# A change to a kernel

A Trainium2 kernel in Tile. Each change is traced through the code before it is run; then its result is given, and at the end why.

## The inputs

From the reference program:

~~~python
D_MODEL = 1024
BATCH = 1
SEQ = 256
DEPTH = 1
N_MEM = 256
NORM_EPS = 1e-6
NEG_INF = -1e30
RWKV_HEADS = 8
RWKV_HEAD_DIM = 64
RWKV_WIDTH = RWKV_HEADS * RWKV_HEAD_DIM
DECAY_LORA = 64
ICLR_LORA = 64
GATE_LORA = 128
RWKV_COLS = 3 * RWKV_WIDTH + DECAY_LORA + ICLR_LORA + GATE_LORA
RWKV_SPLITS = [RWKV_WIDTH, 2 * RWKV_WIDTH, 3 * RWKV_WIDTH, 3 * RWKV_WIDTH + DECAY_LORA, 3 * RWKV_WIDTH + DECAY_LORA + ICLR_LORA]
LN_X_EPS = 64e-5
KK_EPS = 1e-12
MOBA_HEADS = 8
MOBA_HEAD_DIM = 64
MOBA_WIDTH = MOBA_HEADS * MOBA_HEAD_DIM
MOBA_BLOCK = 256
MOBA_TOP_BLOCKS = 3
Q_CHUNK = 64
REL_BUCKETS = 32
REL_MAX_DISTANCE = 4096
N_BRANCHES = 2
IN_COLS = RWKV_COLS + 3 * MOBA_WIDTH + N_BRANCHES * D_MODEL
XATTN_HEADS = 4
XATTN_HEAD_DIM = 128
XATTN_WIDTH = XATTN_HEADS * XATTN_HEAD_DIM
N_GROUPS = 4
EXPERTS_PER_GROUP = 8
N_EXPERTS = N_GROUPS * EXPERTS_PER_GROUP
TOP_K_EXPERTS = 2
D_EXPERT = 512
MOE_BLOCK = 128
DEPTH_2 = 2
N_RET_HEADS = 4
RET_HEAD_DIM = 128
CHUNK = 128
def setup_inputs(seed=0):
    out = dict(first_inputs(seed))
    for name, value in second_inputs(seed + 1).items():
        if name != "x":
            out[name + "_2"] = value
    return out
def setup_inputs(seed=0):
    import zlib
    import numpy as np
    out = dict(_drawn_inputs(seed))
    spreads = {}
    factors = {'mem_norm': 3.395,
     'k_k': 2.808,
     'ln_x_w': 2.684,
     'norm_xattn': 3.407,
     'ret_norm_g_2': 2.804,
     'conv_b_pw1_2': 8.0,
     'conv_b_dw_2': 6.048,
     'conv_ln_b_2': 25.699,
     'conv_b_pw2_2': 7.709,
     'norm_ffn': 2.99,
     'pool_scale_2': 2.913,
     'conv_ln_g_2': 2.824}
    for name, (base, spread) in spreads.items():
        noise = np.random.default_rng([zlib.crc32(name.encode()), seed]).standard_normal(out[name].shape)
        drawn = base * np.exp(spread * noise) if base else spread * noise
        out[name] = jnp.asarray(drawn.astype(out[name].dtype))
    for name, factor in factors.items():
        out[name] = (out[name] * factor).astype(out[name].dtype)
    return out
~~~

## The kernel

This version passes the check below. Parts that the changes do not touch are left out, as marked.

~~~python
from contextlib import ExitStack
import numpy as np
import concourse.bass as bass
from concourse import mybir
F32 = mybir.dt.float32
DVE, ACT, POOL, PE, SP = (getattr(mybir.EngineType, n) for n in ("DVE", "Activation", "Pool", "PE", "SP"))
F32R = mybir.dt.float32r
I32 = mybir.dt.int32
AF = mybir.ActivationFunctionType
OP = mybir.AluOpType
AX = mybir.AxisListType
PSUM = bass.MemoryType.PSUM
# ... lines 13 to 24 left out
    out, at = {}, 0
# ... lines 26 to 37 left out
def constants():
# ... lines 39 to 46 left out
    same = (p[:, None] // 64) == (p[None, :] // 64)
    half = same & (p[:, None] % 64 < 32)
# ... lines 49 to 61 left out
    put("low", np.tile(np.arange(32) - 1000, (128, 1)))
# ... lines 63 to 77 left out
        for tt in range(2):
# ... lines 79 to 125 left out
class Block:
    def __init__(self, ctx, tc, ins, out, probe=None):
        self.tc, self.nc, self.i, self.out, self.probe = tc, tc.nc, ins, out, probe
        pool = lambda n, b, **k: ctx.enter_context(tc.tile_pool(name=n, bufs=b, reuse_waits="tile", **k))
        self.one = pool("one", 1)
        self.places, self.at, self.loads, self.los = [], 0, [], []
# ... lines 132 to 145 left out
    def bank(self, name="ps", p=None):
        return (p or self.pw).tile([128, 512], F32, name=name, tag="w")
    def c(self, name):
        a, b = CST[name]
        return self.cst[:, a:b] if a < KEPT else self.cst1[:, a - KEPT:b - KEPT]
# ... lines 151 to 162 left out
    def row(self, ap, n=1024, name="row"):
# ... lines 164 to 171 left out
    def rsqrt(self, out, x):
# ... lines 173 to 177 left out
        if x.shape[-1] <= 2:
            half = self.small(2, name="rx")[:, 0:x.shape[-1]]
# ... lines 180 to 188 left out
        for _ in range(3):
# ... lines 190 to 192 left out
    def piece(self, of=None):
# ... lines 194 to 198 left out
        self.at = (self.at + 1) % len(self.places)
# ... lines 200 to 205 left out
        self.at = 0
# ... lines 207 to 210 left out
        self.at = 0
# ... lines 212 to 221 left out
    def load(self, src, of=None):
# ... lines 223 to 227 left out
    def load_run(self, src, k, cuts=1):
        raw = self.piece()
        src = src.rearrange("(p k) c -> p (k c)", k=k)
        n = src.shape[1] // cuts
        for a in range(cuts):
            self.loads.append(self.nc.sync.dma_start(out=raw[:, a * n:(a + 1) * n], in_=src[:, a * n:(a + 1) * n]))
        return raw[:, 0:cuts * n].rearrange("p (k c) -> p k c", k=k)
# ... lines 235 to 246 left out
    def halves(self, k0, raw, shared=False, by=None):
# ... lines 248 to 251 left out
        for k in range(0, a, step):
            hi, lo = [self.hl.tile([128, step, b], F32R, name=m, tag="hl") for m in ("whi", "wlo")]
# ... lines 254 to 258 left out
    def weights2(self, src):
# ... lines 260 to 262 left out
        for j in range(2):
            hi, lo = [self.hl.tile([128, 4, 256], F32R, name=m, tag="hl") for m in ("whi", "wlo")]
            part = raw[:, :, j * 256:(j + 1) * 256]
# ... lines 266 to 271 left out
        self.nc.vector.tensor_tensor(lo, psum, hi.bitcast(F32), op=OP.subtract)
    def transpose_split(self, src, hi, lo):
        nc = self.nc
        for tt in range(2):
# ... lines 276 to 278 left out
        ps = self.bank("tr").rearrange("p (b t) -> p b t", b=4)
        for b in range(4):
            self.nc.tensor.transpose(ps[:, b], src[:, b * 128:(b + 1) * 128], self.c("ident"))
        s = slice(tt * 128, (tt + 1) * 128)
        self.split(ps, hi[:, :, s], lo[:, :, s])
    def squares(self, x, out):
        nc = self.nc
        for c in range(2):
            for tt in range(2):
                xs = x[:, tt, c * 512:(c + 1) * 512]
# ... lines 289 to 304 left out
    def scaled(self, x, rs, g, out):
        for tt in range(2):
            self.nc.vector.scalar_tensor_tensor(out[:, tt], x[:, tt], rs[:, tt:tt + 1], g, op0=OP.mult,
                                                op1=OP.mult)
    def operands(self, name="h", room=None, low=None):
# ... lines 310 to 320 left out
    def warm(self, n, src):
        ps = self.bank("warm")
        for _ in range(n):
            self.nc.tensor.matmul(ps[:, 0:128], lhsT=src, rhs=src, start=True, stop=True)
    def along(self, rs, out=None):
        ps = self.bank("along")
        for tt in range(2):
# ... lines 328 to 332 left out
    def out_cols(self, w, h, ps, first=True, last=True):
        nc = self.nc
        hi, lo = h
        for i, (k0, whi, wlo) in enumerate(w):
            nk = whi.shape[1]
            for cb in range(ps.shape[1]):
                s = slice(cb * 128, (cb + 1) * 128)
                for k in range(nk):
                    f = first and i == 0 and k == 0 and cb == 0
                    l = last and i == len(w) - 1 and k == nk - 1 and cb == ps.shape[1] - 1
                    nc.tensor.matmul(ps[:, cb], lhsT=whi[:, k, s], rhs=hi[:, k0 + k], start=f, stop=False)
                    nc.tensor.matmul(ps[:, cb], lhsT=whi[:, k, s], rhs=lo[:, k0 + k], start=False, stop=False)
                    nc.tensor.matmul(ps[:, cb], lhsT=wlo[:, k, s], rhs=hi[:, k0 + k], start=False, stop=l)
# ... lines 346 to 351 left out
    def out_rows(self, w, h, ps, first=True, last=True, cols=slice(None), shared=False, tokens=(0, 1)):
        nc = self.nc
        hi, lo = h
# ... lines 355 to 364 left out
    def wcols(self, name, j, n=256, **how):
        return self.weights(self.i[name][:, j * n:(j + 1) * n].rearrange("(k p) c -> p k c", p=128), **how)
    def wpiece(self, name, j, n=256):
        return self.load(self.i[name][:, j * n:(j + 1) * n].rearrange("(k p) c -> p k c", p=128))
    def start(self):
# ... lines 370 to 380 left out
        hi, lo = h
# ... lines 382 to 388 left out
        ps = self.bank("u", self.pm).rearrange("p (a t) -> p a t", a=2)
        def scale(tt, c):
# ... lines 391 to 397 left out
                nc.tensor.transpose(t[:, b], xn[:, tt, at:at + 128], self.c("ident"))
# ... lines 399 to 401 left out
        def low(t, tt, c):
# ... lines 403 to 415 left out
        with self.tc.manual_schedule(engines={DVE, ACT, POOL, PE}):
# ... lines 417 to 455 left out
    def shift(self, j, h, dst, ps=None):
# ... lines 457 to 466 left out
    def rwkv(self, h):
# ... lines 468 to 475 left out
        gs = self.gs.tile([128, 256], F32, name="gs")
# ... lines 477 to 488 left out
        for tt in range(2):
# ... lines 490 to 529 left out
        ps = self.bank("ksum")
        hsum = c("hsum").rearrange("p (b h) -> p b h", b=4)
        for tt in range(2):
# ... lines 533 to 602 left out
                    nc.tensor.transpose(ps[:, b * 128:(b + 1) * 128], src[:, b, tt * 128:(tt + 1) * 128], c("ident"))
# ... lines 604 to 606 left out
        for tt in range(2):
# ... lines 608 to 615 left out
        ps = self.bank("bon")
        for tt in range(2):
# ... lines 618 to 629 left out
        for ch in range(4):
            tt, c2 = divmod(ch, 2)
            r = slice(c2 * 64, c2 * 64 + 64)
            if c2 == 0:
                py = self.bank("y", self.py).rearrange("p (h d) -> p h d", h=8)
# ... lines 635 to 681 left out
        for tt in range(2):
# ... lines 683 to 699 left out
            pg = self.bank("g")
# ... lines 701 to 706 left out
    def inverse_a(self, ab):
# ... lines 708 to 715 left out
        halves = full.rearrange("(x c) r -> c x r", c=2)[:, :, 0:4096].rearrange("c x (s t) -> c s x t", s=64)
# ... lines 717 to 744 left out
    def inverse_b(self, ab):
        nc, c = self.nc, self.c
        abx = ab.rearrange("p a h e t -> p (a h) e t")
        dt, dn = self.d16
# ... lines 749 to 761 left out
        ps = product(lambda g: diag(abx[:, :, 0], g), lambda g: rows(dn, g), range(4))
        nc.vector.tensor_tensor(v1, ps, c("lev")[:, None].to_broadcast([128, 16, 32]), op=OP.mult)
        pn = product(lambda g: rows(dt, g), lambda g: rows(v1, g), (0, 2))
        pd = product(lambda g: rows(v1, g), lambda g: rows(dt, g), range(4))
        for g in (0, 2):
            nc.vector.tensor_tensor(rows(dn, g), rows(pn, g), rows(dn, g), op=OP.add)
        ps = product(lambda g: abx[g * 32:(g + 1) * 32, :, 0, 32:64], lambda g: rows(dn, g), (0, 2), 1)
# ... lines 769 to 772 left out
        ps = product(lambda g: rows(z, g), lambda g: diag(inv, g), (1, 3), -1)
# ... lines 774 to 776 left out
    def softmax(self, ps, n, scale, bias):
# ... lines 778 to 781 left out
        else:
            nc.vector.scalar_tensor_tensor(lg, ps, scale, bias, op0=OP.mult, op1=OP.add)
            src, scale = lg, 1.0
# ... lines 785 to 798 left out
        ps = self.bank("q").rearrange("p (a t) -> p a t", a=2)
# ... lines 800 to 803 left out
        ps = self.bank("k").rearrange("p (a t) -> p a t", a=2)
# ... lines 805 to 809 left out
        ps = self.bank("v").rearrange("p (a c) -> p a c", a=2)
# ... lines 811 to 820 left out
        for tt in range(2):
# ... lines 822 to 825 left out
        for tt in range(2):
# ... lines 827 to 848 left out
        ps = self.bank("gt").rearrange("p (a t) -> p a t", a=2)
# ... lines 850 to 858 left out
    def merge(self, oa, sa, sb):
        hi, lo = self.operands("mg", self.tx)
# ... lines 861 to 872 left out
    def add_rows(self, name, h, order=1, banks=None, made=None):
        nc = self.nc
        for j in range(2):
# ... lines 876 to 878 left out
            for tt in range(2):
                xs = self.x[:, tt, j * 512:(j + 1) * 512]
                nc.vector.tensor_tensor(xs, xs, ps[tt], op=OP.add)
    def rows_but_last(self, name, h, order=1, made=None, onto=None):
        ps = onto or [[self.bank("r", self.py) for _ in range(2)] for _ in range(2)]
# ... lines 884 to 890 left out
    def enter(self, g, now, then, *rooms):
        nc, x = self.nc, self.x
        products, py, early = self.left
        of = self.load(now)
# ... lines 895 to 899 left out
        half = lambda c: slice(c * 512, (c + 1) * 512)
        place = lambda c, tt: (slice(None), slice(4 * c, 4 * c + 4), slice(tt * 128, tt * 128 + 128))
        turned = {}
        def add(c, tt):
            xs = x[:, tt, half(c)]
            nc.vector.tensor_tensor(xs, xs, py[c][tt], op=OP.add)
            return nc.vector.tensor_tensor(xg[:, tt, half(c)], xs, g[:, half(c)], op=OP.mult).ins
        def turn(c, tt):
            t = turned[c, tt] = self.bank("tr").rearrange("p (b t) -> p b t", b=4)
            for b in range(4):
                at = c * 512 + b * 128
                nc.tensor.transpose(t[:, b], xg[:, tt, at:at + 128], self.c("ident"))
            nc.scalar.activation(h[0][place(c, tt)], t, AF.Copy)
        def low(c, tt):
            nc.vector.tensor_tensor(h[1][place(c, tt)], turned[c, tt], h[0][place(c, tt)].bitcast(F32), op=OP.subtract)
        first = lambda *part: self.part_cols(w, h, ps, *part)
        def square(c, tt):
            sq = self.sq.tile([128, 512], F32, name="sq", tag=f"sq{tt}")
            out, xs = ss[:, 2 * c + tt:2 * c + tt + 1], x[:, tt, half(c)]
# ... lines 919 to 922 left out
        with self.tc.manual_schedule(engines={PE, ACT, DVE, POOL}):
# ... lines 924 to 968 left out
    def cross(self):
        nc, i, c = self.nc, self.i, self.c
        self.marks = [self.loads[n].ins for n in (-6, -4)]
        last, end = self.los[-3].ins, self.los[-1].ins
# ... lines 973 to 979 left out
        half = lambda j: slice(j * 512, (j + 1) * 512)
# ... lines 981 to 989 left out
                nc.tensor.transpose(t[:, b], src[:, tt, j * 512 + b * 128:j * 512 + b * 128 + 128], c("ident"))
# ... lines 991 to 993 left out
        def low(t, to, *at):
            nc.vector.tensor_tensor(to[1][place(*at)], t, to[0][place(*at)].bitcast(F32), op=OP.subtract)
        with self.tc.manual_schedule(engines={PE, ACT, DVE, POOL}):
# ... lines 997 to 1030 left out
            for j in range(2):
                for part in ((0, 0), (0, 1), (1, 0)):
                    self.part_cols(v, h, pq, j, *part)
            nc.scalar.activation(kT[:, 0:2], pm, AF.Copy)
# ... lines 1035 to 1037 left out
        self.out_cols(self.wcols("w_q_x", 1), h, pq[1])
# ... lines 1039 to 1044 left out
        def scores(j):
            for tt in range(2):
                ps = self.bank("xs", self.py).rearrange("p (h k) -> p h k", h=2)
# ... lines 1048 to 1051 left out
        def values(j, w, ps, n):
            self.out_rows(w[n:n + 1], hm, [ps[:, 0], ps[:, 1]], first=not n, last=bool(n), shared=True)
            if n:
                nc.scalar.activation(vm[:, :, j * 256:(j + 1) * 256], ps, AF.Copy)
        def turn(j):
            pT = self.mid(name="xpT").rearrange("p (h m q) -> p h m q", h=2, m=2)
            turned.append(pT)
            for tt in range(2):
                p = probs[2 * j + tt]
                pt = self.bank("xT", self.py)
                for hh in range(2):
                    for mt in range(2):
                        nc.tensor.transpose(pt[:, (hh * 2 + mt) * 128:(hh * 2 + mt + 1) * 128],
                                            p[:, hh, mt * 128:(mt + 1) * 128], c("ident"))
                pv = pt.rearrange("p (h k q) -> p h k q", h=2, k=2)
                nc.scalar.activation(pT[:, :, :, tt * 128:(tt + 1) * 128], pv, AF.Copy)
# ... lines 1068 to 1076 left out
        with self.tc.manual_schedule(engines={PE}):
            self.out_cols(self.wcols("w_kv_x", 1), hm, pm)
            nc.scalar.activation(kT[:, 2:4], pm, AF.Copy)
            scores(0)
            pv = [self.bank("mv").rearrange("p (a c) -> p a c", a=2) for _ in range(2)]
            w = self.wcols("w_kv_x", 2)
# ... lines 1083 to 1085 left out
            turn(0)
            w = self.wcols("w_kv_x", 3)
# ... lines 1088 to 1090 left out
            turn(1)
        return (o[:, 0], o[:, 1]), lambda: attend(1)
    def choose(self, o, attend):
        nc, i = self.nc, self.i
        wh = self.mid(dt=F32R, name="wr")
        both = self.sq.tile([128, 512], F32, name="gr", tag="sq0")[:, 0:296]
        gc, wr = both[:, 0:8], both[:, 8:296]
        nc.gpsimd.dma_start(out=both, in_=i["vec"][:, VEC["norm_ffn"][0]:VEC["router"][1]])
        self.pos = self.rt.tile([128, T], I32, name="pos")
# ... lines 1100 to 1102 left out
        nc.scalar.activation(wh[:, :, 0], wr, AF.Copy)
        nc.gpsimd.tensor_tensor(wh[:, :, 1], wr, wh[:, :, 0].bitcast(F32), op=OP.subtract)
# ... lines 1105 to 1107 left out
        for j in range(2):
            with self.tc.issue_after(self.marks[j]):
# ... lines 1110 to 1114 left out
        ps = [[self.bank("r", self.py) for _ in range(2)] for _ in range(2)]
        def halves(j, k):
            hi, lo = [self.hl.tile([128, 2, 512], F32R, name=m, tag="hl") for m in ("whi", "wlo")]
            nc.scalar.activation(hi, raw[j][:, k:k + 2], AF.Copy)
            nc.vector.tensor_tensor(lo, raw[j][:, k:k + 2], hi.bitcast(F32), op=OP.subtract)
            return [(k, hi, lo)]
        def gained(j, tt):
            s = slice(j * 512, (j + 1) * 512)
            nc.vector.tensor_tensor(self.x[:, tt, s], self.x[:, tt, s], ps[j][tt], op=OP.add)
            turn = lambda a: a.rearrange("q (p k) -> q k p", k=4)
            nc.gpsimd.tensor_tensor(xn[:, tt, s].rearrange("q (k p) -> q k p", k=4), turn(self.x[:, tt, s]), turn(g[:, s]),
                                    op=OP.mult)
        def turned(j, tt):
            t = self.bank("tr").rearrange("p (b t) -> p b t", b=4)
            for b in range(4):
                at = j * 512 + b * 128
                nc.tensor.transpose(t[:, b], self.x[:, tt, at:at + 128], self.c("ident"))
            nc.scalar.activation(h[0][:, 4 * j:4 * j + 4, tt * 128:(tt + 1) * 128], t, AF.Copy)
            return t
        def low(t, j, tt):
            to = (slice(None), slice(4 * j, 4 * j + 4), slice(tt * 128, (tt + 1) * 128))
            nc.vector.tensor_tensor(h[1][to], t, h[0][to].bitcast(F32), op=OP.subtract)
# ... lines 1137 to 1146 left out
        with self.tc.manual_schedule(engines={PE, ACT, DVE}):
            w = [halves(j, 0) for j in range(2)]
# ... lines 1149 to 1151 left out
            w = halves(0, 2)
            self.out_rows(w, o, ps[0], first=False)
            w = halves(1, 2)
# ... lines 1155 to 1159 left out
            for tt in range(2):
                low(t[tt], 0, tt)
# ... lines 1162 to 1164 left out
            low(t[0], 1, 0)
# ... lines 1166 to 1168 left out
            low(t[1], 1, 1)
# ... lines 1170 to 1177 left out
    def route(self):
        nc, c = self.nc, self.c
        pl, ss = self.logits, self.ss
        rooms = [[self.room, 0], [self.rt.tile([128, 200], F32, name="chosen"), 0]]
        self.py_banks = [[self.bank(f"y{tt}{h}", self.py) for h in range(2)] for tt in range(2)]
# ... lines 1183 to 1190 left out
        tt_, ts_, stt = nc.vector.tensor_tensor, nc.vector.tensor_scalar, nc.vector.scalar_tensor_tensor
        bc = lambda a, n: a.unsqueeze(2).to_broadcast([128, 2, n])
        rs = take(2, keep=True)
        self.lasting_rs = rs
# ... lines 1195 to 1204 stand in the diff
        def first(x, n, low, what=OP.is_equal):
            mx, at, ix, mk = take(2), take(2, n), take(2), take(2, n)
            nc.vector.tensor_reduce(mx, x, axis=AX.X, op=OP.max)
            for a in range(2):
                stt(at[:, a], x[:, a], mx[:, a:a + 1], low, op0=OP.is_equal, op1=OP.mult)
            nc.vector.tensor_reduce(ix, at, axis=AX.X, op=OP.min)
            tt_(mk, low[:, None].to_broadcast([128, 2, n]), bc(ix, n), op=what)
            return mx, mk
        gm, others = first(gl, 4, c("low")[:, 0:4], OP.not_equal)
# ... lines 1214 to 1216 left out
                el[:, a].rearrange("p (g e) -> p g e", g=4), op0=OP.mult, op1=OP.add)
        v1, m1 = first(le, 32, c("low"))
        stt(le, m1, -2e30, le, op0=OP.mult, op1=OP.add)
# ... lines 1220 to 1230 stand in the diff
        def rest():
            ms = self.small(2, name="ms")
            tt_(ms, ss[:, 0], ss[:, 1], op=OP.add)
# ... lines 1234 to 1236 left out
            tt_(ge, gl, bc(gm, 4), op=OP.subtract)
# ... lines 1238 to 1241 left out
            tt_(p2, v2, v1, op=OP.subtract)
# ... lines 1243 to 1259 left out
    def overflow(self):
        nc, i = self.nc, self.i
        def load(src, n):
            w = self.ye.tile([128, 2048], F32, name="ow", tag="ye")[:, 0:1024].rearrange("p (k c) -> p k c", k=n)
# ... lines 1264 to 1269 left out
        for tt in range(2):
            h = self.xe.tile([128, 8, 128], F32, name="oT", tag="xe")
            scale = self.hid.tile([128, 256], F32, name="scale", tag="wt")[:, 0:128]
            nc.vector.tensor_scalar(scale, self.c("ident"), self.lasting_rs[:, tt:tt + 1], None, op0=OP.mult)
            for k in range(0, 8, 4):
                ps = self.bank("ot").rearrange("p (b t) -> p b t", b=4)
                for b in range(4):
                    nc.tensor.matmul(ps[:, b], lhsT=self.xn[:, tt, (k + b) * 128:(k + b + 1) * 128], rhs=scale,
                                     start=True, stop=True)
                nc.vector.tensor_copy(h[:, k:k + 4], ps)
            for e in range(32):
                hid = [self.hid.tile([128, 256], F32, name="o" + m, tag=m).rearrange("p (f t) -> p f t", f=2)
                       for m in ("hd", "ht")]
                for f in range(4):
                    pg = self.bank("og").rearrange("p (a t) -> p a t", a=4)
                    for a, name in enumerate(("w_exp_gate", "w_exp_up")):
                        w = load(i[name][e, :, f * 128:(f + 1) * 128], 8)
                        for k in range(8):
                            nc.tensor.matmul(pg[:, a], lhsT=w[:, k], rhs=h[:, k], start=(k == 0), stop=(k == 7))
                    hf = hid[f // 2][:, f % 2]
                    nc.scalar.activation(hf, pg[:, 0], AF.Silu)
                    nc.vector.tensor_tensor(hf, hf, pg[:, 1], op=OP.mult)
                for g in range(4):
                    w = load(i["w_exp_down"][e, :, g * 256:(g + 1) * 256], 4)
# ... lines 1294 to 1296 left out
                    y = self.hid.tile([128, 256], F32, name="oy", tag="wt")
                    nc.vector.tensor_scalar(y, ps, self.over[:, tt, e:e + 1], None, op0=OP.mult)
                    nc.tensor.matmul(self.py_banks[tt][g // 2][:, g % 2 * 256:g % 2 * 256 + 256], lhsT=self.c("ident"),
                                     rhs=y, start=False, stop=False)
    def expert_loads(self):
        i = self.i
        for e in range(32):
# ... lines 1304 to 1311 stand in the diff
            w = next(self.coming, None)
            if w is None:
                break
            self.ready.append(w)
        return self.ready.pop(0)
    def experts(self):
        nc, i, c = self.nc, self.i, self.c
# ... lines 1319 to 1325 stand in the diff
                                        key[:, tt, e:e + 4].unsqueeze(2).to_broadcast([128, 4, CAP]), op=OP.is_equal)
            xe = self.xe.tile([128, 8, 128], F32, name="xe", tag="xe")
            for d4 in range(2):
# ... lines 1329 to 1334 stand in the diff
                if d4 or not e:
                    nc.scalar.activation(xe[:, 4 * d4:4 * d4 + 4], ps, AF.Copy)
                else:
                    nc.vector.tensor_copy(xe[:, 0:4], ps)
            return xe, oh
        quarter = lambda n: slice(n * 32, n * 32 + 32)
        def scales(e, oh):
            ps = self.bank("gs")
            for tt in range(2):
                nc.tensor.matmul(ps[:, 0:4], lhsT=oh[:, tt].rearrange("p e s -> p (e s)"), rhs=gate[:, tt, e:e + 4],
                                 start=(tt == 0), stop=(tt == 1))
            for tt in range(2):
                nc.tensor.matmul(ps[:, 4:5], lhsT=oh[:, tt].rearrange("p e s -> p (e s)"), rhs=rs[:, tt:tt + 1],
                                 start=(tt == 0), stop=(tt == 1))
            gs, scale = self.small(1, name="gs"), self.small(4, name="scale")
            for a in range(4):
# ... lines 1351 to 1359 stand in the diff
                        nc.tensor.matmul(pg[quarter(n), at:at + 128], lhsT=xe[:, 4 * kh + k],
                                         rhs=w[:, k, n // 2, n % 2], start=(at == kh == k == 0),
                                         stop=(at > 0 and kh == 1 and k == 3))
        def turn(hd):
            pt = self.bank("hT")
            nc.tensor.transpose(pt[:, 0:128], hd, c("ident"))
            ht = tile(self.hid, "ht", 256)[:, 0:128]
            nc.vector.tensor_copy(ht, pt[:, 0:128])
            return ht
        def down(ht, pd, half, ahead=0):
            wd = self.next_weights(ahead)
            for k in range(2):
                for n in range(4):
                    nc.tensor.matmul(pd[n % 2][quarter(n), 0:256], lhsT=ht[:, quarter(2 * half + k)],
                                     rhs=wd[:, k, n * 256:(n + 1) * 256], start=(half + k == 0), stop=(half == k == 1))
        def scaled(e, pd, gs, ye):
            q = quarter(e % 4)
            for n in range(4):
                part, s = pd[n % 2][quarter(n), 0:256], slice(n * 256, (n + 1) * 256)
                hi, lo = ye[q, 0, s], ye[q, 1, s]
                nc.scalar.activation(hi, part, AF.Copy, scale=gs[q])
                nc.vector.scalar_tensor_tensor(lo, part, gs[q], hi.bitcast(F32), op0=OP.mult, op1=OP.subtract)
        def outward(e, ht, gs, ye):
            pd = [self.bank("dn")] * 2
            for half in range(2):
                down(ht, pd, half, len(self.places) - 2 if e == LAST and half else 0)
            scaled(e, pd, gs, ye)
        def scatter(oh):
            pt = self.bank("wt")
            for tt in range(2):
                nc.tensor.transpose(pt[:, tt * 128:(tt + 1) * 128], oh[:, tt].rearrange("p e s -> p (e s)"), c("ident"))
            wt = tile(self.hid, "wt", 256, F32R)
            nc.scalar.activation(wt, pt[:, 0:256], AF.Copy)
            return wt
        def add(e, wt, ye):
            for h in range(2):
# ... lines 1396 to 1403 stand in the diff
            if e % 4 == 0:
                group = tile(self.ye, "ye", 2048, F32R).rearrange("p (m d) -> p m d", m=2)
            if e % 4 == 3:
                wt = scatter(oh)
            outward(e, ht, gs, group)
# ... lines 1409 to 1432 stand in the diff
            nc.vector.scalar_tensor_tensor(now, pg[:, 128:256], sc, now, op0=OP.mult, op1=OP.mult)
            if e == 31:
                nc.gpsimd.tensor_tensor(self.rows[:, 1], self.rows[:, 0], self.rows[:, 1], op=OP.mult)
            if ht is not None:
                finish(e - 1, ht, *of)
            hd = now
            if e == LAST:
                finish(e, turn(hd), *mine)
                hd = None
# ... lines 1442 to 1444 left out
                    self.overflow()
        self.ready = [self.next_weights() for _ in range(2)]
        self.trig = self.tables(self.piece(self.at_last))
        self.only_lasting()
# ... lines 1449 to 1461 stand in the diff
        ang, n, r = w[:, 0:256], w[:, 256:512], w[:, 512:768]
        ts_, stt = nc.vector.tensor_scalar, nc.vector.scalar_tensor_tensor
        nc.vector.tensor_copy(ang, pi)
        ts_(ang, ang, c("freq"), None, op0=OP.mult)
        magic = 12582912.0
        for at, off in ((0, 0.25), (256, 0.0)):
# ... lines 1468 to 1479 left out
    def retention(self, py):
# ... lines 1481 to 1483 left out
        h = self.operands(room=self.aside, low=self.t9)
        xg = self.big(name="xg", room=self.tx).rearrange("p (a b) -> p a b", a=2)
        half = lambda c2: slice(c2 * 512, (c2 + 1) * 512)
        def gained(tt, c2):
            nc.vector.tensor_tensor(xg[:, tt, half(c2)], py[tt][c2], gg[:, half(c2)], op=OP.mult)
        w0 = []
        for k0 in range(0, 8, 4):
            hi, lo = [self.hl.tile([128, 4, 256], F32R, name=m, tag="hl") for m in ("whi", "wlo")]
            w0.append((k0, hi, lo))
        def weights0(k0, by, n=2):
            _, hi, lo = w0[k0 // 4]
# ... lines 1495 to 1501 stand in the diff
                for k in range(4):
                    nc.tensor.matmul(ps0[:, cb], lhsT=w0[k0 // 4][1 + wm][:, k, cb * 128:(cb + 1) * 128],
                                     rhs=h[hm][:, k0 + k], start=(first and cb + k == 0),
                                     stop=(last and cb + k == 4))
        def turned(tt, c2):
            t = self.bank("tr").rearrange("p (b t) -> p b t", b=4)
            for b in range(4):
                at = c2 * 512 + b * 128
                nc.tensor.transpose(t[:, b], xg[:, tt, at:at + 128], c("ident"))
            return t
        place = lambda tt, c2: (slice(None), slice(4 * c2, 4 * c2 + 4), slice(tt * 128, tt * 128 + 128))
        def high(t, *at):
            nc.scalar.activation(h[0][place(*at)], t, AF.Copy)
        def low(t, *at):
            nc.vector.tensor_tensor(h[1][place(*at)], t, h[0][place(*at)].bitcast(F32), op=OP.subtract)
        def kept(tt, c2, by):
            if by is nc.scalar:
                nc.scalar.activation(x[:, tt, half(c2)], py[tt][c2], AF.Copy)
            else:
                nc.vector.tensor_copy(x[:, tt, half(c2)], py[tt][c2])
        weights0(0, nc.gpsimd)
# ... lines 1523 to 1529 left out
        gained(1, 1)
        t01 = turned(0, 1)
        products0(0, 0, 0, first=True)
# ... lines 1533 to 1543 stand in the diff
        products0(4, 0, 1)
        products0(4, 1, 0, last=True)
        kept(0, 0, nc.scalar)
        kept(0, 1, nc.vector)
        kept(1, 0, nc.scalar)
        kept(1, 1, nc.vector)
        self.region.__exit__(None, None, None)
# ... lines 1551 to 1571 left out
        nc.vector.tensor_tensor(rs, r1, rr[:, 2:4], op=OP.mult)
        for tt in range(2):
            nc.scalar.activation(x[:, tt], xf[:, tt], AF.Copy, scale=r1[:, tt:tt + 1])
        self.show("xf", x)
# ... lines 1576 to 1582 stand in the diff
        trig = self.pr.tile([128, 512], F32, name="trigr", tag="pr").rearrange("p (a t) -> p a t", a=2)
        nc.vector.tensor_tensor(trig, self.trig.rearrange("p (a t) -> p a t", a=2),
                                r[:, None].to_broadcast([128, 2, 256]), op=OP.mult)
        vec, src = self.vectors(self.vc, "pool_scale", "w_taps")
# ... lines 1587 to 1591 left out
        for n in range(2):
            q = self.mid(name="q2").rearrange("p (b t) -> p b t", b=4)
            sw = self.mid(name="sw").rearrange("p (b t) -> p b t", b=4)
            for j in range(2):
                ps = early[2 * n + j]
                s = slice(2 * j, 2 * j + 2)
                nc.scalar.activation(sw[0:64, s], ps[64:128], AF.Copy)
                nc.scalar.activation(sw[64:128, s], ps[0:64], AF.Copy)
# ... lines 1600 to 1610 left out
        for n in range(3):
            t = self.mid(name="v2").rearrange("p (a c) -> p a c", a=2)
            for j in range(2):
                ps = self.bank("v2").rearrange("p (a c) -> p a c", a=2)
                self.out_rows(self.wcols("ret_w_in_2", 4 + 2 * n + j), h, [ps[:, 0], ps[:, 1]], shared=True)
                for tt in range(2):
                    nc.scalar.activation(t[:, tt, j * 256:(j + 1) * 256], ps[:, tt], AF.Silu if n == 1 else AF.Copy,
                                         scale=rs[:, tt:tt + 1])
            vg.append(t)
        v, g, u = vg
        po = [self.bank(f"ro{tt}", self.py) for tt in range(2)]
        for hd in range(4):
            hs = slice(hd * 128, (hd + 1) * 128)
            ps = self.bank("rs")
            nc.tensor.matmul(ps[:, 0:256], lhsT=kT[:, hd, 0:128], rhs=qT[:, hd], start=True, stop=True)
            nc.tensor.matmul(ps[:, 256:384], lhsT=kT[:, hd, 128:256], rhs=qT[:, hd, 128:256], start=True, stop=True)
            s = self.pr.tile([128, 512], F32, name="rsm", tag="pr")[:, 0:384]
            nc.vector.scalar_tensor_tensor(s, ps[:, 0:384], 128.0 ** -0.5, dec[:, hd], op0=OP.mult, op1=OP.mult)
# ... lines 1629 to 1631 left out
        hi, lo = self.operands("cc")
# ... lines 1633 to 1636 left out
        for tt in range(2):
            for hd in range(4):
                nc.vector.bn_stats(st[:, tt, hd], pov[tt][:, hd])
        for tt in range(2):
            for hd in range(4):
                nc.vector.bn_aggr(mv[:, tt, hd], st[:, tt, hd])
# ... lines 1643 to 1646 left out
        for tt in range(2):
            for hd in range(4):
                nc.vector.tensor_scalar(ro[:, tt, hd], pov[tt][:, hd], mv[:, tt, hd, 0:1],
                                        rv[:, tt * 4 + hd:tt * 4 + hd + 1], op0=OP.subtract, op1=OP.mult)
            rf = ro[:, tt].rearrange("p h d -> p (h d)")
            nc.vector.tensor_tensor(rf, rf, g[:, tt], op=OP.mult)
        for gi in range(4):
            gs = slice(gi * 128, (gi + 1) * 128)
            ps = self.bank("pl")
            for tt in range(2):
                nc.tensor.matmul(ps[:, 0:256], lhsT=u[:, tt, gs], rhs=pm[:, gi, tt], start=(tt == 0), stop=(tt == 1))
            y = self.pr.tile([128, 512], F32, name="ply", tag="pr")
            nc.scalar.activation(y[:, 0:256], ps[:, 0:256], AF.Copy)
# ... lines 1660 to 1663 left out
            self.split(z, hi[:, 4 + gi], lo[:, 4 + gi])
        self.transpose_split(ro.rearrange("p a h d -> p a (h d)"), hi[:, 0:4], lo[:, 0:4])
        self.rows_but_last("mix_w_out_2", (hi, lo), order=-1)
    def ffn(self, layer, beside=iter(())):
# ... lines 1668 to 1674 left out
        py = [[self.bank(f"f{tt}{c}", self.py) for tt in range(2)] for c in range(2)]
        n = FF // 256
        half = lambda c: slice(c * 512, (c + 1) * 512)
        rows = lambda f: self.weights(wd[f * 256:(f + 1) * 256].rearrange("(k p) c -> p k c", p=128))
        cols = lambda w, f: self.weights(cut(w, f))
        def down(f, a):
            w = rows(f)
            for c in range(2):
                self.out_rows(w, a, py[c], first=(f == 0), last=False, cols=half(c))
        prev = None
        for f in range(n):
            pg = p0
            if f:
                pg = self.bank("fg").rearrange("p (a t) -> p a t", a=2)
                self.out_cols(cols(wg, f), h, pg)
            pu = self.bank("fu").rearrange("p (a t) -> p a t", a=2)
            self.out_cols(cols(wu, f) if f else w1, h, pu)
# ... lines 1692 to 1694 left out
            nc.vector.tensor_tensor(s, pg, rb, op=OP.mult)
            nc.scalar.activation(s, s, AF.Silu)
            scaled = nc.gpsimd.tensor_tensor(s, s, rb, op=OP.mult)
            if f > 1:
                with self.tc.issue_after(scaled.ins):
# ... lines 1700 to 1708 left out
            elif prev is not None:
                down(*prev)
            prev = (f, (a[:, 0], a[:, 1]))
        w = rows(n - 1)
        def products(c, tt):
            self.out_rows(w, prev[1], py[c], first=False, cols=half(c), tokens=(tt,))
        def before(c, tt):
            self.out_rows(w2, a2, py[c], first=False, last=False, cols=half(c), tokens=(tt,))
        self.left = (before, products, py) if layer else (products, py, False)
    def conv_weights(self):
        shape = [128, 32, 32]
        self.w4 = self.wc.tile([128, 32 * len(BY_PE), 32], F32, name="w4")
        for n in range(len(BY_PE)):
# ... lines 1722 to 1724 left out
            yield
    def conformer(self):
# ... lines 1727 to 1729 left out
        half = lambda j: i["conv_w_pw1_2"][:, j // 2 * 256 + j % 2 * 1024:][:, 0:256].rearrange("(k p) c -> p k c", p=128)
        h, p0, w1, rs = self.enter(gain, half(0), half(1), self.tx)
# ... lines 1732 to 1740 left out
        sums = self.bank("sums", self.py)
# ... lines 1742 to 1767 left out
        both = self.cq.tile([128, 2, 256], F32, name="both")
        odd = self.cq.tile([128, len(BY_DVE), 256], F32, name="odd")
        def add(pairs):
            nonlocal total
            for pair in pairs:
                if total is not None:
                    for m in range(2):
                        nc.vector.tensor_tensor(both[:, m], total[m], pair[m], op=OP.add)
                total = pair if total is None else (both[:, 0], both[:, 1])
# ... lines 1777 to 1785 left out
        ps = [None, None]
        with self.tc.manual_schedule(engines={DVE, ACT, POOL}):
# ... lines 1788 to 1849 left out
        hi, lo = self.operands("z", self.t8, self.tx)
# ... lines 1851 to 1853 left out
                nc.tensor.matmul(pr[j][tt], lhsT=c("ident")[:, 0:1].to_broadcast([128, 128]),
                                 rhs=bo[:, j * 512:(j + 1) * 512], start=True, stop=False)
# ... lines 1856 to 1858 left out
        with self.tc.manual_schedule(engines={PE, DVE, ACT, POOL}):
# ... lines 1860 to 1865 left out
            scale = self.along(rv)
# ... lines 1867 to 1965 left out
    def last(self):
        nc, x = self.nc, self.x
        before, products, py = self.left
# ... lines 1969 to 1971 left out
        half = lambda c: slice(c * 512, (c + 1) * 512)
        ss = self.small(4, name="ss").rearrange("p (t c) -> p t c", t=2)
        def add(c, tt):
            xs = x[:, tt, half(c)]
            products(c, tt)
            nc.vector.tensor_tensor(xs, xs, py[c][tt], op=OP.add)
            sq = self.sq.tile([128, 512], F32, name="sq", tag=f"sq{c}")
            nc.scalar.activation(sq, xs, AF.Square, scale=1.0 / 32, accum_out=ss[:, tt, c:c + 1])
            if c or not tt:
                nc.gpsimd.tensor_tensor(xg[:, tt, half(c)], xs, g[:, half(c)], op=OP.mult)
        def store(tt):
# ... lines 1983 to 1985 left out
            for c in range(2):
                to, xs = o[:, tt, half(c)], xg[:, tt, half(c)]
# ... lines 1988 to 1995 left out
        with self.tc.manual_schedule(engines={PE, ACT, DVE, POOL}):
# ... lines 1997 to 2006 left out
def build(tc, ins, out, probe=None):
    with ExitStack() as ctx:
        Block(ctx, tc, ins, out, probe).run()
def kernel(**inputs):
# ... lines 2011 to 2015 left out
    arrays, ins = {}, {}
    for name, a in lay_out(inputs).items():
        arrays[f"in_{name}_dram"] = a
        ins[name] = nc.dram_tensor(f"in_{name}_dram", a.shape, _mybir.dt.from_np(a.dtype), kind="ExternalInput").ap()
# ... lines 2020 to 2024 left out
~~~

## The check

Each version is built for the chip and then run in the instruction-level simulator with its race detector on. The run must end, and the outputs must be finite and agree with the reference within bounds. A version can fail by a data race, a semaphore race, a deadlock, NaN or inf, wrong values, a read of memory that it has not written, or a refusal by the build. The simulator fills memory that was never written with NaN and refuses most reads of bytes that still belong to an earlier tile. Tile gives a tile its slot at its first write; tiles of one tag take their slots in the order in which the code first writes them, while other ready work may be reordered; a deadlock over slots is found when the kernel is built.

## Change 1, to the kernel above

~~~diff
--- before.py
+++ after.py
@@ -1195,10 +1195,13 @@
         key, gate, over = [take(2, 32, keep=True) for _ in range(3)]
         most = take(1, keep=True).bitcast(I32)
         lg = take(2, 36)
-        for tt in range(2):
-            for h in range(2):
-                nc.tensor.matmul(self.py_banks[tt][h], lhsT=c("ident"), rhs=self.x[:, tt, h * 512:(h + 1) * 512],
-                                 start=True, stop=False)
+        def kept(tt, h):
+            nc.tensor.matmul(self.py_banks[tt][h], lhsT=c("ident"), rhs=self.x[:, tt, h * 512:(h + 1) * 512],
+                             start=True, stop=False)
+        region = self.tc.manual_schedule(engines={PE})
+        region.__enter__()
+        for tt, h in ((0, 0), (0, 1), (1, 0)):
+            kept(tt, h)
         nc.vector.tensor_copy(lg, pl[:, :, 1])
         tt_(lg, lg, pl[:, :, 0], op=OP.add)
         gl, el = lg[:, :, 0:4], lg[:, :, 4:36]
@@ -1220,11 +1223,12 @@
         v2, m2 = first(le, 32, c("low"))
         sel = take(2, 32)
         tt_(sel, m1, m2, op=OP.add)
-        self.warm(7, c("ident"))
         pr = self.bank("rank")
         nc.tensor.matmul(pr[:, 0:32], lhsT=c("tri"), rhs=sel[:, 0], start=True, stop=True)
         nc.tensor.matmul(pr[:, 32:64], lhsT=c("ones"), rhs=sel[:, 0], start=True, stop=False)
         nc.tensor.matmul(pr[:, 32:64], lhsT=c("tri"), rhs=sel[:, 1], start=False, stop=True)
+        kept(1, 1)
+        region.__exit__(None, None, None)
         ts_(key, sel, -1000.0, 1000.0, op0=OP.mult, op1=OP.add)
         tt_(key, key, pr[:, 0:64].rearrange("p (a e) -> p a e", a=2), op=OP.add)
         room, top = [take(2, 4), take(2), take(2), take(2)], take(2, keep=True)
@@ -1304,8 +1308,11 @@
             for name in ("w_exp_gate", "w_exp_up"):
                 for kh in range(2):
                     yield self.load_run(i[name][e, kh * 512:(kh + 1) * 512], 4)
+                if e == 31 and name == "w_exp_gate":
+                    for h in range(2):
+                        yield self.load_run(i["w_exp_down"][30, h * 256:(h + 1) * 256], 2)
             for d in range(e - (e not in (0, LAST + 1)), e + (e in (LAST, 31))):
-                for h in range(2):
+                for h in range(2 * (e < 31 or d == 31)):
                     yield self.load_run(i["w_exp_down"][d, h * 256:(h + 1) * 256], 2, 2 if d == 31 and h else 1)
     def next_weights(self, ahead=0):
         while len(self.ready) < ahead + 1:
@@ -1319,7 +1326,7 @@
         self.ready, self.coming = [], self.expert_loads()
         py, xn, key, gate, rs = self.py_banks, self.xn, self.key, self.gate, self.lasting_rs
         tile = lambda pool, name, w, dt=F32: pool.tile([128, w], dt, name=name, tag=name)
-        def gather(e):
+        def gather(e, between=None):
             oh = tile(self.oh, "oh", 256).rearrange("p (a e s) -> p a e s", a=2, e=4)
             for tt in range(2):
                 nc.vector.tensor_tensor(oh[:, tt], c("slot")[:, None].to_broadcast([128, 4, CAP]),
@@ -1329,6 +1336,8 @@
                 ps = self.bank("xe").rearrange("p (a s) -> p a s", a=4)
                 for a in range(4):
                     d = 4 * d4 + a
+                    if between and d == 6:
+                        between(xe)
                     for tt in range(2):
                         nc.tensor.matmul(ps[:, a], lhsT=xn[:, tt, d * 128:(d + 1) * 128],
                                          rhs=oh[:, tt].rearrange("p e s -> p (e s)"), start=(tt == 0), stop=(tt == 1))
@@ -1351,9 +1360,11 @@
                 for n in range(4):
                     nc.vector.tensor_copy(scale[quarter(n), a:a + 1], ps[quarter(a), 4:5])
                 nc.vector.tensor_copy(gs[quarter(a)], ps[quarter(a), a:a + 1])
+                if e == 28:
+                    nc.vector.tensor_copy(self.gs4[quarter(a)], ps[quarter(3), 3:4])
             return gs, scale
-        def inward(xe, pg, at):
-            for kh in range(2):
+        def inward(xe, pg, at, halves=(0, 1)):
+            for kh in halves:
                 w = self.next_weights().rearrange("p k (h c t) -> p k h t c", h=2, t=2)
                 for k in range(4):
                     for n in range(4):
@@ -1396,8 +1407,12 @@
                 for m in range(2):
                     for tt in range(2):
                         nc.tensor.matmul(py[tt][h], lhsT=wt[:, tt * 128:(tt + 1) * 128],
-                                         rhs=ye[:, m, h * 512:(h + 1) * 512], start=False,
-                                         stop=(e == 28 and m == 1))
+                                         rhs=ye[:, m, h * 512:(h + 1) * 512], start=False, stop=False)
+        def alone(wt):
+            own = tile(self.oh, "oh", 256, F32R)
+            for n in range(4):
+                nc.vector.tensor_copy(own[quarter(n)], wt[quarter(3)])
+            return own
         group = None
         def finish(e, ht, oh, gs):
             nonlocal group
@@ -1409,24 +1424,38 @@
             if e % 4 == 3:
                 add(e - 3, wt, group)
         hd = mine = None
+        self.gs4 = self.rt.tile([128, 1], F32, name="gs4")
         for e in range(32):
             of = mine
             if e % 4 == 0:
-                xe, oh = gather(e)
-                if not e:
+                if e:
+                    xe, oh = gather(e)
+                else:
+                    pg = self.bank("gu")
+                    with self.tc.manual_schedule(engines={PE}):
+                        xe, oh = gather(e, lambda xe: inward(xe[:, :, quarter(0)], pg, 0, (0,)))
+                        inward(xe[:, :, quarter(0)], pg, 0, (1,))
+                        inward(xe[:, :, quarter(0)], pg, 128)
                     self.rest()
             if e == 26:
                 self.rows = self.beside("rows", self.t8).rearrange("p (n d) -> p n d", n=2)
                 for n, ap in enumerate((i["norm_final"], i["mixer_norm_g_2"][0])):
                     nc.gpsimd.dma_start(out=self.rows[:, n], in_=ap.partition_broadcast(128))
             xs = xe[:, :, quarter(e % 4)]
-            pg = self.bank("gu")
-            inward(xs, pg, 0)
+            if e:
+                pg = self.bank("gu")
+                inward(xs, pg, 0)
             if e % 4 == 0:
                 gs, scale = scales(e, oh)
                 mine = oh, gs
             ht = None if hd is None else turn(hd)
-            inward(xs, pg, 128)
+            if e == 31:
+                finish(30, ht, *of)
+                wt = scatter(oh)
+                add(28, wt[0:96], group[0:96])
+                ht, wt = None, alone(wt)
+            if e:
+                inward(xs, pg, 128)
             now = tile(self.hid, "hd", 256)[:, 0:128]
             sc = scale[:, e % 4:e % 4 + 1]
             nc.scalar.activation(now, pg[:, 0:128], AF.Silu, scale=sc)
@@ -1449,13 +1478,21 @@
         self.first = self.load_halves(i["ret_w_in_2"][:, 0:256].rearrange("(k p) c -> p k c", p=128))
         self.region = self.tc.manual_schedule(engines={PE, ACT, DVE, POOL})
         self.region.__enter__()
-        oh, gs = mine
-        ht, wt = turn(hd), scatter(oh)
-        pd = [self.bank("dn") for _ in range(2)]
+        ht = turn(hd)
+        pd = self.bank("dn")
         for half in range(2):
-            down(ht, pd, half)
-        scaled(31, pd, gs, group)
-        add(28, wt, group)
+            down(ht, [pd, pd], half)
+        ye = self.xe.tile([128, 1024], F32R, name="ye31", tag="xe")[:, 0:512].rearrange("p (m d) -> p m d", m=2)
+        nc.scalar.activation(ye[:, 0], pd[:, 0:256], AF.Copy, scale=self.gs4)
+        nc.vector.scalar_tensor_tensor(ye[:, 1], pd[:, 0:256], self.gs4, ye[:, 0].bitcast(F32), op0=OP.mult,
+                                       op1=OP.subtract)
+        for h in range(2):
+            for m in range(2):
+                for tt in range(2):
+                    for n in (2 * h, 2 * h + 1):
+                        nc.tensor.matmul(py[tt][h][:, n % 2 * 256:n % 2 * 256 + 256],
+                                         lhsT=wt[quarter(n), tt * 128:(tt + 1) * 128], rhs=ye[quarter(n), m],
+                                         start=False, stop=(m == 1 and n % 2 == 1))
     def tables(self, w):
         nc, c, pi = self.nc, self.c, self.pos
         t, w = w[:, 0:512], w[:, 512:1280]
@@ -1495,7 +1532,8 @@
             part = self.first[:, k0:k0 + 4]
             nc.scalar.activation(hi, part, AF.Copy)
             for k in range(0, 4, n):
-                by.tensor_tensor(lo[:, k:k + n], part[:, k:k + n], hi[:, k:k + n].bitcast(F32), op=OP.subtract)
+                low = by.tensor_tensor(lo[:, k:k + n], part[:, k:k + n], hi[:, k:k + n].bitcast(F32), op=OP.subtract)
+            return low
         ps0 = self.bank("q2").rearrange("p (a t) -> p a t", a=2)
         def products0(k0, wm, hm, first=False, last=False):
             for cb in range(2):
@@ -1533,11 +1571,11 @@
         t11 = turned(1, 1)
         low(t00, 0, 0)
         low(t10, 1, 0)
-        weights0(4, nc.gpsimd)
         high(t01, 0, 1)
         high(t11, 1, 1)
         low(t01, 0, 1)
         low(t11, 1, 1)
+        end = weights0(4, nc.vector, 4)
         products0(0, 1, 0)
         products0(0, 0, 1)
         products0(4, 0, 0)
@@ -1576,7 +1614,9 @@
         early = [ps0]
         for j in range(1, 4):
             ps = self.bank("q2", self.py).rearrange("p (a t) -> p a t", a=2)
-            self.out_cols(self.wcols("ret_w_in_2", j), h, ps)
+            with self.tc.issue_after(end.ins):
+                w = self.wcols("ret_w_in_2", j)
+            self.out_cols(w, h, ps)
             early.append(ps)
         r = self.gr.tile([128, 256], F32, name="r", tag="r")
         self.along(rs, r)
~~~

### Trace

1. The hunks in order.
- route, start: the four `start=True` copies of `self.x` into `py_banks` become `kept(tt, h)`; three run inside a new PE manual region.
- route, rank: `self.warm(7, ...)` goes; `kept(1, 1)` follows the rank matmuls; the region closes.
- expert_loads: the down weights of expert 30 move between gate and up of expert 31.
- gather: a hook `between(xe)` at `d == 6`.
- scales, inward: new `gs4` written at `e == 28`; `inward` takes `halves`.
- add: `stop=False` always; new `alone(wt)` in tag "oh", F32R.
- expert loop: trip 0 interleaves gather and inward; trip 31 finishes expert 30 early and adds rows 0:96.
- tail: one "dn" bank, `ye31` in tag "xe", 16 new matmuls into `py[tt][h]` from `wt[quarter(n)]` and `ye[quarter(n)]`.
- retention: `weights0(4, ...)` moves to DVE with `n=4`; `wcols` is issued after `end`.

2. Does the manual region in route deadlock? PE order is three `kept`, three rank matmuls, `kept(1, 1)`. The rank matmuls need `sel` from DVE, which needs `lg` from `pl`, written before route. Nothing on DVE before `sel` waits on a later PE instruction. `kept(1, 1)` has `start=True` on its own bank `py_banks[1][1]`, so it clears no bits in `pr`. `warm` only wrote a scratch bank; no wait on data goes with it. Closed.

3. Does the load order match the consumption order? For `e == 31` the generator yields gate kh0, kh1, down30 h0, h1, up kh0, kh1. The `d` range is 30..31, assuming LAST is below 30 (its value is left out). For `d = 30`, `2 * (False or False) = 0` loads; for `d = 31`, two loads. The consumer on trip 31 runs `inward(xs, pg, 0)` (2 pieces), `finish(30, ...)` to `down` twice (2 pieces), `inward(xs, pg, 128)` (2 pieces). After the loop, `self.ready` takes the two down31 pieces. On trip 0: gate kh0 in the hook, gate kh1, then up kh0 and kh1. The orders agree.

4. Is `xe` read before it is written on trip 0? The hook fires at `d4 = 1, a = 2`. `inward(..., (0,))` reads `xe[:, 4 * 0 + k]`, k = 0..3, written by `nc.scalar.activation(xe[:, 0:4], ps, AF.Copy)` at the end of `d4 = 0` (`not e` is true). Half 1 is read after gather returns. `pg` is a different tile from `ps`, so its `start` leaves the "xe" bank alone. Live "w" banks at that point: `pg` and the two "xe" banks. The first "xe" bank is released by an ACT copy that needs no later PE work; the pool depth is left out. `pg` is allocated first but first written after both "xe" banks.

5. `gs4`: `scales(28, oh)` copies `ps[quarter(3), 3:4]` into `gs4[quarter(a)]` for a = 0..3. That is the gate of expert 31's 32 slots, placed in all 128 partitions. It is written on trip 28 and read in the tail. The cross-quadrant copy has a single input and a 4-byte dtype. Correct.

6. Trip 31. `of = mine` is the pair set at e = 28. `finish(30)` has `e % 4 == 2`, so it runs only `outward` and fills `group[64:96]`; quarters 0 and 1 were filled on trips 29 and 30. `add(28, wt[0:96], group[0:96])` contracts over 96 partitions from 0 and never reads the unwritten quarter 3. `ht = None` skips the second `finish`.

7. Slots for `alone`. `own` takes a slot of tag "oh". The `oh` of group 28 is last read by `scatter(oh)`, which precedes `alone`, so even a single slot frees. `ye31` in tag "xe" waits for the `xe` read by `inward(xs, pg, 128)`, issued before the tail. Sizes are 256 and 1024 four-byte words, equal to the existing tiles. `own[quarter(n)]` holds the slot-to-token map of expert 31 for n = 0..3, written as F32R by DVE.

8. Tail values. `down(ht, [pd, pd], half)` writes `pd[quarter(n), 0:256]`: slots by output columns n*256..n*256+255, with `start` at `half + k == 0` per quadrant. All 128 partitions are written, so the whole-tile copy into `ye[:, 0]` and `ye[:, 1]` reads written data. Each final matmul adds columns `n*256` into `py[tt][n // 2]` at offset `n % 2 * 256`, on bits set by `kept`. The arithmetic is right.

9. Row tiles in `down`. In half 0, k = 0 reads `ht[:, quarter(0)]`, a column slice, and `wd[:, k, ...]`; both start at partition 0 with K = 128. The outputs differ by column tile only. No row-tile pair arises there.

10. Do the final matmuls collide in a bank? Operands are `wt[quarter(n), ...]` and `ye[quarter(n), m]`, K = 32, starting at partition 32n. The Trainium skill, "TensorE: Matmul & The Clock Gate", says the row tile follows from the operands' start partition and that matmuls on different row groups run concurrently. First trip, h = 0, m = 0, tt = 0: n = 0 writes `py[0][0][:, 0:256]` from row tile 0; n = 1 writes `py[0][0][:, 256:512]` from row tile 32. Both outputs span 128 partitions, so all four quadrants of one bank. Middle trip, h = 0, m = 1, tt = 1: the same pair in `py[1][0]`. Last trip, h = 1, m = 1, tt = 1: row tiles 64 and 96 into `py[1][1]`. The two are adjacent on PE, touch disjoint columns, and have no data dependency.

11. What orders them? The Trainium skill, "PSUM — Partial Sum Buffer", states that different row tiles may not access one bank at the same time, that software must synchronise them, and that such writes raise a collision error. Tile gives two TensorE instructions queue order only, which does not suffice across row tiles. The manual schedule fixes issue order and adds no wait. No printed line puts a semaphore between n = 2h and n = 2h + 1. This is a PSUM bank conflict, repeated 8 times. The old `add(28, wt, group)` used K = 128 and had no such pair.

12. Retention. `weights0(4, nc.vector, 4)` runs one `tensor_tensor` and returns it as `end`; it precedes `products0(4, 0, 0)`, which reads `hi`. Both SBUF inputs start at partition 0. `issue_after(end.ins)` points back to an instruction of the closed region, so no cycle forms from the printed lines.

13. Weighing. Steps 2 to 9 and 12 close. The fault in steps 10 and 11 occurs on every schedule, since the conflicting pair is consecutive in a fixed PE order. A refusal over F32R operands on 32-row tiles cannot be shown from the printed lines. The forecast is a bank conflict on `py[0][0]` at the first pair of final matmuls, reported as a data race.

Verdict before the run: it fails with a data race (chance of passing: 27 in 100).

### Result

The version failed with a data race.

~~~text
PsumBankConflict: PSUM bank conflict (core 0): PE WRITE(y00_3917) and the earlier PE WRITE(y00_3917) both use PSUM bank 4, partitions 0-31, and nothing orders them: the earlier instruction is PE instruction #5246 and engine PE is only synchronized with PE instructions through #5245. PSUM collision: two Tensor Engine matmuls from different row tiles (stationary operands at SBUF partitions 0 and 32, tiling mode 32x128) write the same PSUM bank quadrant (partitions 0-127 and 0-127) without ordering. The PE array runs different row tiles of one tiling mode concurrently; on trn2 this is NRT error 1004 (PSUM_COLLISION) at 4 or more fp32 columns per matmul and silently wrong sums at 1-2 columns.
Prior Instruction I-17196 :  PE Matmult wait:S[Activation_49]>=656 out=[dt.float32@y00_3917_set:[[512, 128], [1, 256]]] in=[dt.float32r@ye31_17193_set:[[1024, 32], [1, 256]], dt.float32r@oh_17096_set:[[256, 32], [1, 128]]] start_tensor_calc=False stop_tensor_calc=False tile_size=(32, 128) tile_position=(0, 0) 
Current Instruction I-17197 :  PE Matmult out=[dt.float32@y00_3917_set+256:[[512, 128], [1, 256]]] in=[dt.float32r@ye31_17193_set+32768:[[1024, 32], [1, 256]], dt.float32r@oh_17096_set+8192:[[256, 32], [1, 128]]] start_tensor_calc=False stop_tensor_calc=False tile_size=(32, 128) tile_position=(32, 0) 
~~~

## Trying a fix

Steps 10 and 11 found this fault: the message's I-17196 (row tile at partition 0) and I-17197 (row tile at partition 32) are n = 0 and n = 1, both writing `y00_3917` in bank 4 without ordering. A repair must give every `py` bank one row tile while keeping the single-bank tail of expert 31.

~~~diff
--- before.py
+++ after.py
@@ -1362,5 +1362,5 @@
                 nc.vector.tensor_copy(gs[quarter(a)], ps[quarter(a), a:a + 1])
                 if e == 28:
-                    nc.vector.tensor_copy(self.gs4[quarter(a)], ps[quarter(3), 3:4])
+                    nc.vector.tensor_copy(self.gs4[quarter(a), a % 2:a % 2 + 1], ps[quarter(3), 3:4])
             return gs, scale
         def inward(xe, pg, at, halves=(0, 1)):
@@ -1425,5 +1425,6 @@
                 add(e - 3, wt, group)
         hd = mine = None
-        self.gs4 = self.rt.tile([128, 1], F32, name="gs4")
+        self.gs4 = self.rt.tile([128, 2], F32, name="gs4")
+        nc.gpsimd.memset(self.gs4, 0.0)
         for e in range(32):
             of = mine
@@ -1483,15 +1484,16 @@
         for half in range(2):
             down(ht, [pd, pd], half)
-        ye = self.xe.tile([128, 1024], F32R, name="ye31", tag="xe")[:, 0:512].rearrange("p (m d) -> p m d", m=2)
-        nc.scalar.activation(ye[:, 0], pd[:, 0:256], AF.Copy, scale=self.gs4)
-        nc.vector.scalar_tensor_tensor(ye[:, 1], pd[:, 0:256], self.gs4, ye[:, 0].bitcast(F32), op0=OP.mult,
-                                       op1=OP.subtract)
+        ye = self.xe.tile([128, 1024], F32R, name="ye31", tag="xe").rearrange("p (m d) -> p m d", m=2)
+        for a in range(2):
+            s, by = slice(a * 256, (a + 1) * 256), self.gs4[:, a:a + 1]
+            nc.scalar.activation(ye[:, 0, s], pd[:, 0:256], AF.Copy, scale=by)
+            nc.vector.scalar_tensor_tensor(ye[:, 1, s], pd[:, 0:256], by, ye[:, 0, s].bitcast(F32), op0=OP.mult,
+                                           op1=OP.subtract)
         for h in range(2):
+            q = slice(h * 64, h * 64 + 64)
             for m in range(2):
                 for tt in range(2):
-                    for n in (2 * h, 2 * h + 1):
-                        nc.tensor.matmul(py[tt][h][:, n % 2 * 256:n % 2 * 256 + 256],
-                                         lhsT=wt[quarter(n), tt * 128:(tt + 1) * 128], rhs=ye[quarter(n), m],
-                                         start=False, stop=(m == 1 and n % 2 == 1))
+                    nc.tensor.matmul(py[tt][h], lhsT=wt[q, tt * 128:(tt + 1) * 128], rhs=ye[q, m],
+                                     start=False, stop=(m == 1))
     def tables(self, w):
         nc, c, pi = self.nc, self.c, self.pos
~~~

Each final matmul now contracts 64 partitions; row tile 0 writes only `py[tt][0]`, row tile 64 only `py[tt][1]`. The zeros in `gs4` blank the foreign 256 columns, so the sums stay the same. `ye31` fills the 1024 words it already reserved, and `gs4` grows by one word. Left are an objection to the memset or the 64-row F32R operands, and a hidden second fault, likely in slots or in retention. Chance of passing: 77 in 100.

The patched version passed the check.

The pass confirms the values of expert 31 and the freedom from a conflict in simulation, not on a chip, where the patched version was not run. The patch cures the fault and keeps the change; it merges the two quarters of one bank into one 64-partition matmul, and for that it adds a memset and a second pair of scaling instructions. "A repair must give every `py` bank one row tile" is too strong: a wait between the two matmuls on a bank would also do. No other printed place needs mending.

## Why change 1 failed

The deciding rule stands in the message and in the Trainium skill, "PSUM — Partial Sum Buffer": different row tiles must not access one bank at once, and software must synchronize them. Disjoint columns and queue order do not help. Before the change, `add(28, wt, group)` contracted over all 128 partitions, so a single full-height tile made every tail write to `py[tt][h]`.

A chip would be harmed (not run): at 256 columns per matmul, skill page and message both give error 1004.

The trace in hindsight. Step 10 decided it, with step 11 finding no wait. The count of 8 pairs (2 × 2 × 2) and 16 matmuls holds. Step 3 assumed the left-out LAST and step 4 the left-out pool depth; the failing version built without a deadlock over slots, which settles the pool depth, and the patched version's matching values bear out the load order. The doubt about a refusal of F32R on 32-row tiles is settled: the failing version built and ran to these matmuls. The gate values of step 5 and the layout of `pd` in step 8, which the patched version keeps, were compared with the reference in its run and agree within bounds. The trace named no second fault, and the patched version's run showed none.

To carry over. When a change issues matmuls whose operands start at different 32-partition offsets, for example by splitting a K = 128 matmul, list the PSUM bank and quadrants each one writes: two row tiles of one tiling mode into one bank quadrant must be moved to separate banks or quadrants, merged into one row tile, or separated by a wait or an explicit drain, even at disjoint columns and in fixed PE order.
